# A change to a kernel

A Trainium2 kernel in raw Bass for eight cores. Each change is traced through the code before it is run; then its result is given, and at the end why.

## The inputs

From the reference program:

~~~python
D_MODEL = 2048
BATCH = 32
SEQ = 256
DEPTH = 1
DEC_BATCH = 2
DEC_SEQ = 1024
PAST_LEN = 256
GRID_W = 64
D_SSM = 1024
SSM_CH = 16
SSM_GROUPS = D_SSM // SSM_CH
SSM_STATE = 64
N_HEADS = 8
N_KV_HEADS = 2
HEAD_DIM = 128
Q_PER_KV = N_HEADS // N_KV_HEADS
D_ATTN = N_HEADS * HEAD_DIM
D_KV = N_KV_HEADS * HEAD_DIM
WINDOW = 128
BLOCK = 128
D_FF = 5632
CONV_WIDTH = 3
ROPE_THETA = 10000.0
EPS = 1e-6
NEG_INF = -1e30
IN_COLS = D_SSM + D_ATTN + 2 * D_KV + 2 * D_MODEL
def setup_inputs(seed: int = 0) -> dict:
    key = jax.random.key(seed)
    ks = jax.random.split(key, 32)
    nrm = jax.random.normal
    f32 = jnp.float32
    L = DEPTH
    lam_im_base = math.pi * jnp.arange(SSM_STATE, dtype=f32)
    return {
        'x_prompt': nrm(ks[0], (BATCH, SEQ, D_MODEL), f32),
        'x_sample': nrm(ks[1], (DEC_BATCH, DEC_SEQ, D_MODEL), f32),
        'cache_k': nrm(ks[2], (DEC_BATCH, L, PAST_LEN, N_KV_HEADS, HEAD_DIM), f32),
        'cache_v': nrm(ks[3], (DEC_BATCH, L, PAST_LEN, N_KV_HEADS, HEAD_DIM), f32),
        'state_ssm_re': 0.1 * nrm(ks[4], (DEC_BATCH, L, 2, SSM_GROUPS, SSM_STATE), f32),
        'state_ssm_im': 0.1 * nrm(ks[5], (DEC_BATCH, L, 2, SSM_GROUPS, SSM_STATE), f32),
        'c': nrm(ks[6], (DEC_BATCH, D_MODEL), f32),
        'c_ctx': nrm(ks[7], (D_MODEL,), f32),
        'norm_mix_g': 1.0 + 0.01 * nrm(ks[8], (L, D_MODEL), f32),
        'norm_ffn_g': 1.0 + 0.01 * nrm(ks[9], (L, D_MODEL), f32),
        'w_mod': 0.5 * D_MODEL ** -0.5 * nrm(ks[10], (L, D_MODEL, 6 * D_MODEL), f32),
        'b_mod': 0.01 * nrm(ks[11], (L, 6 * D_MODEL), f32),
        'w_in': D_MODEL ** -0.5 * nrm(ks[12], (L, D_MODEL, IN_COLS), f32),
        'ssm_lambda_re': -0.5 + 0.01 * nrm(ks[13], (L, 2, SSM_GROUPS, SSM_STATE), f32),
        'ssm_lambda_im': lam_im_base + 0.01 * nrm(ks[14], (L, 2, SSM_GROUPS, SSM_STATE), f32),
        'ssm_log_dt': jax.random.uniform(ks[15], (L, 2, SSM_GROUPS), f32,
                                         minval=math.log(1e-3), maxval=math.log(1e-1)),
        'ssm_b_re': (2 * SSM_CH) ** -0.5 * nrm(ks[16], (L, 2, SSM_GROUPS, SSM_STATE, SSM_CH), f32),
        'ssm_b_im': (2 * SSM_CH) ** -0.5 * nrm(ks[17], (L, 2, SSM_GROUPS, SSM_STATE, SSM_CH), f32),
        'ssm_c_re': SSM_STATE ** -0.5 * nrm(ks[18], (L, 2, SSM_GROUPS, SSM_CH, SSM_STATE), f32),
        'ssm_c_im': SSM_STATE ** -0.5 * nrm(ks[19], (L, 2, SSM_GROUPS, SSM_CH, SSM_STATE), f32),
        'ssm_d': nrm(ks[20], (L, D_SSM), f32),
        'w_glu': D_SSM ** -0.5 * nrm(ks[21], (L, D_SSM, D_SSM), f32),
        'attn_sink': 0.5 * nrm(ks[22], (L, N_HEADS), f32),
        'w_ssm_o': D_SSM ** -0.5 * nrm(ks[23], (L, D_SSM, D_MODEL), f32),
        'w_attn_o': D_ATTN ** -0.5 * nrm(ks[24], (L, D_ATTN, D_MODEL), f32),
        'w_out': D_MODEL ** -0.5 * nrm(ks[25], (L, D_MODEL, D_MODEL), f32),
        'w_up': D_MODEL ** -0.5 * nrm(ks[26], (L, D_MODEL, 2 * D_FF), f32),
        'conv_w': CONV_WIDTH ** -0.5 * nrm(ks[27], (L, CONV_WIDTH, 2 * D_FF), f32),
        'conv_b': 0.01 * nrm(ks[28], (L, 2 * D_FF), f32),
        'w_down': D_FF ** -0.5 * nrm(ks[29], (L, D_FF, D_MODEL), f32),
        'final_norm_g': 1.0 + 0.01 * nrm(ks[30], (D_MODEL,), f32),
    }
~~~

## The kernel

This version passes the check below. Parts that the changes do not touch are left out, as marked.

~~~python
import math
import numpy as np
import concourse.bass as bass
import concourse.mybir as mybir
from concourse.bass_utils import run_bass_kernel_spmd
F32 = mybir.dt.float32
BF16 = mybir.dt.bfloat16
ACT = mybir.ActivationFunctionType
ALU = mybir.AluOpType
AX = mybir.AxisListType
NTOK = 1280
NJ = 160
TB = [(0, 480), (480, 480), (960, 320)]
TBF = [(0, 512), (512, 512), (1024, 256)]
D = 2048
DFF = 5632
GC = 8
NG = 64 // GC
SCALE = 128 ** -0.5
EPS = 1e-6
PI = math.pi
IN_SPECS = {
    "xT": (128, 16, NTOK), "cond": (128, 32), "bmod": (128, 96), "gvec": (128, 48),
    "wmod": (48, 128, 16, 256), "wqk": (6, 128, 16, 256), "wu": (4, 128, 16, 256),
    "wgs": (8, 128, 16, 256), "wga": (8, 128, 16, 256), "wglu": (2, 128, 8, 512), "wso": (4, 128, 8, 512),
# ... lines 26 to 32 stand in the diff
    "convw": (128, 3, 88), "convb": (128, 88), "edge": (128, 2, NJ),
}
# ... lines 35 to 41 stand in the diff
NSLAB = _at
class Book:
    def __init__(self, nc, value, place):
# ... lines 45 to 47 left out
        self.place = place
# ... lines 49 to 54 left out
    def done(self, name, *keys, by=1):
        n = self.now[name] = self.now.get(name, 0) + by
        for k in keys:
            self.value[name, k] = n
        return self.sem(name), by
    def at(self, name, key):
        return self.sem(name), self.value.get((name, key), 1 if self.first else None)
class Banks:
    def __init__(self, book, psum, ids):
        self.book = book
        self.psum = psum
        self.ids = ids
        self.n = 0
        self.held = {}
    def take(self, e, name, key):
        i = self.ids[self.n % len(self.ids)]
        self.n += 1
        if i in self.held:
            e.wait_ge(*self.book.at(*self.held[i]))
        self.held[i] = (name, key)
        self.book.place[name, key] = i
        return self.psum[:, i * 512:(i + 1) * 512]
    def cleared(self, e, banks):
        for i in banks:
            if i in self.held:
                e.wait_ge(*self.book.at(*self.held[i]))
    def of(self, name, key):
        i = self.book.place.get((name, key), 0)
        return self.psum[:, i * 512:(i + 1) * 512]
def emit(nc, value, place):
    book = Book(nc, value, place)
    done, at = book.done, book.at
    din = {k: nc.dram_tensor(k, list(s), F32, kind="ExternalInput").ap() for k, s in IN_SPECS.items()}
    dout = {k: nc.dram_tensor(k, list(s), F32, kind="ExternalOutput").ap() for k, s in OUT_SPECS.items()}
    def scr(name, shape, dt=F32):
        return nc.dram_tensor(name, list(shape), dt).ap()
# ... lines 91 to 96 left out
    slab_T = scr("slab_T", [2, NG, 128, NSLAB])
    base0 = (nc.sbuf_base + 31) // 32 * 32
    cur = [base0]
    def tile(name, n, dt=F32):
        t = nc.alloc_sbuf_tensor_at(name, [128, n], dt, offset=cur[0]).ap()
        cur[0] += (n * (4 if dt == F32 else 2) + 31) // 32 * 32
        assert cur[0] <= 229344, (name, cur[0])
        return t
    psum = nc.alloc_psum_tensor("psum", [128, 4096], F32).ap()
    psum_b = psum.bitcast(BF16)
    ring = Banks(book, psum, [4, 5, 6, 7])
    wring = Banks(book, psum, [0, 1, 2, 3])
    def bank(i):
        return psum[:, i * 512:(i + 1) * 512]
# ... lines 111 to 117 left out
    def const(name, as_name, dt=F32):
        return tile(as_name, int(np.prod(IN_SPECS[name][1:])), dt)
    psw_f = const("psw", "psw_f")
    mmask = const("mmask", "mmask_f")
    cond_f = const("cond", "cond_f")
    bmod = const("bmod", "bmod_f")
    gvec = const("gvec", "gvec_f")
    sgn = const("sgn", "sgn_f")
# ... lines 126 to 129 left out
    modv = tile("modv", 192)
    a1 = tile("a1", 32)
    a2 = tile("a2", 32)
    NS = 4
    WB = cur[0]
    wbuf = [tile("wbuf%d" % i, 4096, BF16) for i in range(NS)]
    XM = cur[0]
    xm3 = tile("xm", 16 * NTOK, BF16).rearrange("p (k t) -> p k t", k=16)
    BASE = cur[0]
    scv = scb.rearrange("p (k c) -> p k c", c=2)
    modv3 = modv.rearrange("p (c t) -> p c t", t=2)
    a1v = a1.rearrange("p (k t) -> p k t", t=2)
    a2v = a2.rearrange("p (k t) -> p k t", t=2)
    gv = gvec.rearrange("p (a k) -> p a k", a=3)
    sh1 = modv3[:, 0:16, :]
# ... lines 145 to 147 left out
    sg_p = sgn[:, 0:1]
    mmask3 = mmask.rearrange("p (d n) -> p d n", d=2)
    def ij(t):
        return t.rearrange("p (i j) -> p i j", j=NJ)
    def part_a(t):
# ... lines 153 to 159 stand in the diff
        worder.append((nm, b))
        fills += [(nm, m, ti) for m in (2 * b, 2 * b + 1) for ti in range(3)]
        for _ in range(1 + i % 2 if i < 20 else 1):
# ... lines 163 to 167 left out
    n_mix = len(worder)
    worder += [("wglu", b) for b in range(2)]
    for b in range(4):
        worder += [("wso", b), ("wao", b)]
# ... lines 172 to 192 stand in the diff
                e.wait_ge(*at("pe_lin", ("w", "wupa", 20)))
            if b == 1:
                e.wait_ge(*at("pe_lin", ("w", "wupb", 20)))
            if b == 2:
                e.wait_ge(*at("pe_lin", ("w", "wupa", 21)))
            if b >= NDS:
                e.wait_ge(*at("pe_lin", ("w", "wdown", b - NDS)))
            e.dma_start(out=wd[b % NDS], in_=din["wdown"][b].rearrange("p k n -> p (k n)")).then_inc(*done("wd%d" % (b % NDS), b, by=16))
    def arrive(e, who, p):
        e.drain().then_inc(*done("stage_" + who, p))
    def meet(e, p):
# ... lines 204 to 232 stand in the diff
    vT = tile("vT", 2 * NTOK, BF16)
    U = tile("U", 64 * NJ, BF16)
# ... lines 235 to 241 stand in the diff
    PBst = tile("PBst", GC * 128, BF16)
    PBsw = tile("PBsw", GC * 128, BF16)
    Wst = tile("Wst", GC * 128, BF16)
# ... lines 245 to 257 left out
    s2 = tile("s2", GC * NJ)
    tsel = tile("tsel", GC * 5)
    zt_at = cur[0]
# ... lines 261 to 267 stand in the diff
    h0 = h0_t.rearrange("p (d g) -> p d g", d=2)
    bm = bm_t.rearrange("p (d j) -> p d j", d=2)
    hfin4 = hfin.rearrange("p (d g q) -> p d g q", d=2, g=64)
    cur[0] = BASE + 2 * NTOK * 2
# ... lines 272 to 292 left out
    cur[0] = XM
    msrc = tile("msrc", 16 * NTOK, BF16).rearrange("p (k t) -> p k t", k=16)
    cur[0] = BASE + 2 * NTOK * 2 + 2 * 8 * NTOK * 2
# ... lines 296 to 298 left out
    cur[0] = END - 2 * NST * 480 * 4 - 4 * NTOK * 4 - 2 * NTOK * 2
    sqs = [tile("sqs%d" % i, NTOK) for i in range(2)]
    rt = tile("rt", NTOK)
# ... lines 302 to 308 left out
        cur[0] = END - 2 * NST * 480 * 4 - 4 * NTOK * 4 - 2 * NTOK * 2 - (m + 1) * NTOK * 4
# ... lines 310 to 312 left out
    cur[0] = XM
# ... lines 314 to 322 left out
    NDS = 3
    cur[0] = WB
# ... lines 325 to 330 left out
        cur[0] = row_at[m]
        x2.append(tile("x2_%d" % m, NTOK))
    cur[0] = row_at[11] + NTOK * 4
    fsq = tile("fsq", 480, BF16)
    cur[0] = BASE + NTOK * 4
# ... lines 336 to 385 stand in the diff
            e.wait_ge(*at("n1_pe", bi - 1))
        e.activation(out=sq_t.rearrange("p (k t) -> p k t", k=16), in_=x3[:, :, bi * 320:(bi + 1) * 320], func=ACT.Square).then_inc(
# ... lines 388 to 428 stand in the diff
        rn = S["rn"].rearrange("p (k g) -> p k g", k=8)
        if d == 0:
            e.wait_ge(*at("const0", "all"))
        else:
            e.wait_ge(*at("pre_dve", (0, "end")))
        e.activation(out=S["dt"], in_=ssmp[:, d, 2, :], func=ACT.Exp).then_inc(*done("pre_act", (d, "dt")))
        e.wait_ge(*at("pre_dve", (d, "mg")))
        for k in range(9):
            e.activation(out=rp[:, k, :], in_=S["mg"], func=ACT.Exp, scale=float(k)).then_inc(*done("pre_act", (d, "rp")))
        for k in range(8):
            e.activation(out=rn[:, k, :], in_=S["mg"], func=ACT.Exp, scale=-float(k)).then_inc(*done("pre_act", (d, "rn_")))
        e.activation(out=S["s"], in_=S["th"], func=ACT.Sin, scale=1.0 / 64).then_inc(*done("pre_act", (d, "s")))
        e.activation(out=S["c"], in_=S["th"], func=ACT.Sin, scale=1.0 / 64, bias=PI / 2).then_inc(*done("pre_act", (d, "c"), (d, "rn")))
    def dve_pre(e, d):
        S = pre
        n = [0]
        def after():
            if n[0]:
                e.wait_ge(*at("pre_dve", (d, n[0])))
            n[0] += 1
            return done("pre_dve", (d, n[0]), (d, "end"))
        def tt(out, in0, in1, op):
            s = after()
            e.tensor_tensor(out=out, in0=in0, in1=in1, op=op).then_inc(*s)
        def stt(out, in0, scalar, in1, op0, op1):
            s = after()
            e.scalar_tensor_tensor(out=out, in0=in0, scalar=scalar, in1=in1, op0=op0, op1=op1).then_inc(*s)
        def beside(out, in0, in1, op):
            n[0] += 1
            e.tensor_tensor(out=out, in0=in0, in1=in1, op=op).then_inc(*done("pre_dve", (d, n[0]), (d, "end")))
        def scaled(out, in0, scalar, op):
            s = after()
            e.tensor_scalar(out=out, in0=in0, scalar1=scalar, scalar2=None, op0=op).then_inc(*s)
        def copy(out, in_):
            s = after()
            e.tensor_copy(out=out, in_=in_).then_inc(*s)
# ... lines 465 to 471 left out
        def rows(nm, k):
            return S[nm].rearrange("p (k g) -> p k g", k=k)
        lamre, lamim = ssmp[:, d, 0, :], ssmp[:, d, 1, :]
        e.wait_ge(*at("pre_act", (d, "dt")))
# ... lines 476 to 478 left out
        e.wait_ge(*at("pre_act", (d, "c")))
        for it in range(6):
            tt(S["ta"], S["c"], S["c"], ALU.mult)
            beside(S["tb"], S["s"], S["s"], ALU.mult)
            stt(S["s"], S["c"], 2.0, S["s"], ALU.mult, ALU.mult)
            tt(S["c"], S["ta"], S["tb"], ALU.subtract)
# ... lines 485 to 491 stand in the diff
            s = after()
            e.memset(zero[:, 0, :], 0.0).then_inc(*s)
        copy(pc[:, 1, :], S["c"])
        copy(ps_[:, 1, :], S["s"])
# ... lines 496 to 507 left out
        copy(Rc[:, 1, :], Pc[:, 16, :])
        copy(Rs[:, 1, :], Ps[:, 16, :])
        doublings(Rc, Rs, 9)
        rp, rn = rows("rp", 9), rows("rn", 8)
# ... lines 512 to 539 stand in the diff
        tt(S["ta"], lamre, lamre, ALU.mult)
        beside(S["tb"], lamim, lamim, ALU.mult)
        tt(S["ta"], S["ta"], S["tb"], ALU.add)
        s = after()
        e.reciprocal(out=S["inv"], in_=S["ta"]).then_inc(*s)
        tt(S["ta"], S["nre"], lamre, ALU.mult)
        beside(S["tb"], S["nim"], lamim, ALU.mult)
        tt(S["ta"], S["ta"], S["tb"], ALU.add)
        tt(S["fre"], S["ta"], S["inv"], ALU.mult)
        tt(S["ta"], S["nim"], lamre, ALU.mult)
# ... lines 550 to 567 stand in the diff
    SEL = (slice(31, NJ, 32), slice(0, NJ, 32))
    def v3g(t):
# ... lines 570 to 585 left out
    def pe_fills(e, n):
        for nm, m, ti in next_fills("pe", n):
            if nm == "wmod":
                ps = ring.take(e, "ev_act", (nm, m, ti))
                e.wait_ge(*at(wsem(nm, m), (nm, m)))
                wv = weights(nm, m, 16)
# ... lines 592 to 598 left out
            b, mi = m // 2, m % 2
            if mi == 0 and ti == 0:
                e.wait_ge(*at(wsem(nm, b), (nm, b)))
            wv = weights(nm, b, 16)
            ps = ring.take(e, "ev_act", (nm, m, ti))
# ... lines 604 to 609 left out
    def act_fills(e, n):
        for nm, m, ti in next_fills("act", n):
            ps = ring.of("ev_act", (nm, m, ti))
# ... lines 613 to 629 left out
        for nm, m, ti in next_fills("sp", n):
# ... lines 631 to 646 left out
    def pe_u(e, m):
        b, mi = m // 2, m % 2
        if mi == 0:
            e.wait_ge(*at(wsem("wu", b), ("wu", b)))
        wv = weights("wu", b, 16)
        for ti, (t0, n_) in enumerate(TB):
            ps = ring.take(e, "ev_act", ("wu", m, ti))
            for k in range(16):
                if m == 0 and ti == 0:
                    e.wait_ge(*at("xm_dve" if k % 2 == 0 else "xm_act", k))
                mm = e.matmul(ps[:, :n_], lhsT=wv[:, k, mi * 128:(mi + 1) * 128], rhs=xm3[:, k, t0:t0 + n_], start=(k == 0), stop=(k == 15))
            if mi == 1 and ti == 2:
                mm.then_inc(*done("pe_lin", ("wu", m, ti), ("w", "wu", b)))
            else:
                mm.then_inc(*done("pe_lin", ("wu", m, ti)))
    def act_u(e, m):
        for ti, (t0, n_) in enumerate(TB):
            e.wait_ge(*at("pe_lin", ("wu", m, ti)))
            if m >= 2 and ti == 0:
                e.wait_ge(*at("st_u%d" % (m % 2), m - 2))
            e.activation(out=um[m % 2][:, t0:t0 + n_], in_=ring.of("ev_act", ("wu", m, ti))[:, :n_], func=ACT.Identity).then_inc(
                *done("ev_act", ("wu", m, ti)))
    def sp_u(e, m):
        e.wait_ge(*at("ev_act", ("wu", m, 2)))
        e.dma_start(out=u_T[m * 128:(m + 1) * 128, :], in_=um[m % 2]).then_inc(*done("st_u%d" % (m % 2), m, by=16))
    def sp_u_back(e, m):
        src = u_T[m * 128:(m + 1) * 128, :].rearrange("(g c) (s j) -> s c g j", g=GC, s=8)
        e.wait_ge(*at("st_u%d" % (m % 2), m))
        for s in range(8):
            e.dma_start(out=U3[s * 16:(s + 1) * 16, m * GC:(m + 1) * GC, :], in_=src[s]).then_inc(*done("ld_u%d" % m, "all", by=16))
    def sp_slab(e, r):
        gc, d = rounds[r]
        if r >= 2:
# ... lines 680 to 686 stand in the diff
            e.dma_start(out=t, in_=flat(nm)).then_inc(*done("const1", "all", by=16))
    def dve_x(e, r):
        gc, d = rounds[r]
        sl, cs = slabs[r % 2], cslab[r % 2]
        shape = [128, GC, 8, 16]
        e.wait_ge(*at("ld_s%d" % (r % 2), r))
        def outer(w, to, X, L1, Y, L2):
            x, l1 = X.unsqueeze(2).broadcast_to(shape), slab_part(sl, L1).unsqueeze(3).broadcast_to(shape)
            y, l2 = Y.unsqueeze(2).broadcast_to(shape), slab_part(sl, L2).unsqueeze(3).broadcast_to(shape)
            o1 = s1[:, 0:1024].rearrange("p (g s c) -> p g s c", g=GC, s=8)
            o2 = s2[:, 0:1024].rearrange("p (g s c) -> p g s c", g=GC, s=8)
            e.tensor_tensor(out=o1, in0=x, in1=l1, op=ALU.mult).then_inc(*done("ss_dve", (w, "x", r)))
            e.tensor_tensor(out=o2, in0=y, in1=l2, op=ALU.mult).then_inc(*done("ss_dve", (w, "y", r)))
            e.wait_ge(*at("ss_dve", (w, "y", r)))
            e.tensor_tensor(out=to, in0=s1[:, 0:1024], in1=s2[:, 0:1024], op=ALU.subtract).then_inc(*done("ss_dve", (w, r)))
        if r >= 1:
# ... lines 703 to 713 stand in the diff
        mk = mmask3[:, d, :].unsqueeze(1).broadcast_to([128, 4, 128])
        if r >= 3:
# ... lines 716 to 720 left out
    def dve_tables(e, r):
        sl = slabs[r % 2]
# ... lines 723 to 734 left out
        e.tensor_tensor(out=v(s1), in0=coarse("ca"), in1=fine("cb"), op=ALU.mult)
        e.tensor_tensor(out=v(s2), in0=coarse("sa"), in1=fine("sb"), op=ALU.mult).then_inc(*done("ss_dve", ("t1", r)))
# ... lines 737 to 739 left out
        e.tensor_tensor(out=v(s1), in0=coarse("ca"), in1=fine("sb"), op=ALU.mult)
        e.tensor_tensor(out=v(s2), in0=coarse("sa"), in1=fine("cb"), op=ALU.mult).then_inc(*done("ss_dve", ("t2", r)))
        e.wait_ge(*at("ss_dve", ("t2", r)))
        e.tensor_tensor(out=sinT, in0=s1, in1=s2, op=ALU.add).then_inc(*done("ss_dve", ("sin", r), ("tab", r)))
    def act_rho(e, r):
        gc, d = rounds[r]
# ... lines 746 to 797 left out
        gc, d = rounds[r]
# ... lines 799 to 810 left out
        sl = slice(lo * NJ, hi * NJ)
# ... lines 812 to 822 left out
        gc, d = rounds[r]
# ... lines 824 to 845 left out
    def pe_sel(e, r):
        gc, d = rounds[r]
        ps = ring.take(e, "ss_dve", ("sel", r))
        e.wait_ge(*at("ss_dve", ("scan", r)))
        e.matmul(ps[:, 0:GC * 5], lhsT=psw_f, rhs=vj(Vd)[:, :, SEL[d]], start=True, stop=True).then_inc(*done("ss_pe", ("sel", r)))
    def dve_sel(e, r):
        gc, d = rounds[r]
# ... lines 853 to 861 left out
    def pe_y(e, gc, t):
        lo, hi = TRIO[t]
        r = 2 * gc
        ps = ring.take(e, "ss_act", ("y", gc, t))
# ... lines 866 to 878 left out
        mm.then_inc(*done("ss_pe", ("y", gc, t)))
    def act_y(e, gc, t):
        lo, hi = TRIO[t]
        e.wait_ge(*at("ss_pe", ("y", gc, t)))
        if gc >= 1:
            e.wait_ge(*at("st_z", gc - 1))
# ... lines 885 to 887 left out
        e.activation(out=zt[:, lo * NJ:hi * NJ], in_=ring.of("ss_act", ("y", gc, t))[:, :(hi - lo) * NJ], func=ACT.Gelu).then_inc(
            *done("ss_act", ("y", gc, t)))
    def sp_z(e, gc):
        to = z_T[gc * 128:(gc + 1) * 128, :].rearrange("(g c) (i j) -> i c g j", g=GC, i=8)
        e.wait_ge(*at("ss_act", ("y", gc, 2)))
# ... lines 893 to 914 stand in the diff
                pe_y(e, r // 2 - 1, 0)
                pe_fills(e, 1)
# ... lines 917 to 939 left out
                pe_m(e, r + 1)
            pe_fills(e, 1)
# ... lines 942 to 959 stand in the diff
            act_fills(e, 1)
            if r >= 2 and r % 2 == 0:
# ... lines 962 to 1032 left out
        for nm, t in (("ropeC", ropeC), ("ropeS", ropeS), ("sink", sink)):
# ... lines 1034 to 1156 left out
        cs = chunks(t)
# ... lines 1158 to 1179 left out
        e.reciprocal(out=stat[t % 6][:, 2:3], in_=stat[t % 6][:, 1:2]).then_inc(*done("at_dve", ("rec", t)))
# ... lines 1181 to 1294 left out
        for i, (nm, m, ti) in enumerate(gtiles):
# ... lines 1296 to 1299 left out
        for j, (nm, m, ti) in enumerate(mtiles):
# ... lines 1301 to 1314 left out
        for nm, t in (("convw", convw), ("convb", convb), ("edge", edge)):
# ... lines 1316 to 1326 left out
        for j, (nm, m, ti) in enumerate(mtiles):
# ... lines 1328 to 1341 left out
        for ci, part in ((0, part_a), (1, part_b)):
# ... lines 1343 to 1381 left out
        for ti, (t0, n) in enumerate(TB):
# ... lines 1383 to 1391 left out
        for ti, (t0, n) in enumerate(TB):
# ... lines 1393 to 1396 left out
        for ti, (t0, n) in enumerate(TB):
# ... lines 1398 to 1400 left out
        for ti, (t0, n) in enumerate(TB):
# ... lines 1402 to 1421 left out
        e.wait_ge(*at(wsem("wupa", 0), ("wupa", 0)))
        e.wait_ge(*at(wsem("wupb", 0), ("wupb", 0)))
        wv = {"a": weights("wupa", 0, 16), "b": weights("wupb", 0, 16)}
# ... lines 1425 to 1433 left out
            e.wait_ge(*at(wsem("wupa", b), ("wupa", b)))
# ... lines 1435 to 1441 left out
                        e.wait_ge(*at(wsem("wupb", b), ("wupb", b)))
# ... lines 1443 to 1492 left out
        dring.held[i] = ("up_dve", ("r", 43, "a"))
    dring.held[4] = ("up_dve", ("r", 43, "b"))
# ... lines 1495 to 1536 left out
        t0, n = TB[ti]
# ... lines 1538 to 1552 left out
    def pe_final(e):
        for ti, (t0, n) in enumerate(TB):
            ps = dring.take(e, "nf_act", ("rt", ti))
# ... lines 1556 to 1558 left out
        for ti, (t0, n) in enumerate(TB):
# ... lines 1560 to 1562 left out
        for ti, (t0, n) in enumerate(TB):
# ... lines 1564 to 1570 left out
    def step(e, who, p):
        arrive(e, who, p)
        meet(e, p)
# ... lines 1574 to 1589 left out
        ring.ids = list(range(8))
# ... lines 1591 to 1595 left out
    def act(e):
        e.wait_ge(*at("const0", "all"))
        e.activation(out=scb, in_=cond_f, func=ACT.Silu).then_inc(*done("scb", "all"))
        act_pre(e, 0)
        act_norm1(e, 0)
        act_norm1(e, 1)
# ... lines 1602 to 1609 stand in the diff
        step(e, "act", 2)
        act_merge(e)
# ... lines 1612 to 1615 left out
    def dve(e):
        e.memset(ones_b, 1.0).then_inc(*done("ones", "all"))
        dve_pre(e, 0)
        dve_norm1(e, 0)
        dve_norm1(e, 1)
# ... lines 1621 to 1628 stand in the diff
        dve_att(e)
        step(e, "dve", 2)
# ... lines 1631 to 1649 left out
def build():
    value, place = {}, {}
# ... lines 1652 to 1662 left out
def kernel(x_prompt, x_sample, cache_k, cache_v, state_ssm_re, state_ssm_im, c, c_ctx,
# ... lines 1664 to 1669 left out
    shared = {}
# ... lines 1671 to 1689 left out
    psw = np.zeros((128, 128), np.float32)
# ... lines 1691 to 1693 left out
    shared["psw"] = psw
    sidx = np.arange(128) // 16
    shared["mmask"] = np.stack([(sidx[None, :] >= sidx[:, None]), (sidx[:, None] >= sidx[None, :])], axis=1).astype(np.float32)
# ... lines 1697 to 1704 stand in the diff
    for d in range(2):
        ssmp[:, d, 0, :] = dup(lre[d])
        ssmp[:, d, 1, :] = dup(lim[d])
# ... lines 1708 to 1724 stand in the diff
    shared["sgn"] = sg
    shared["dvec"] = np.ascontiguousarray(np.tile(f(ssm_d)[0].reshape(64, 16).T, (8, 1)))
    shared["sink"] = np.ascontiguousarray(np.broadcast_to(f(attn_sink)[0][None, :], (128, 8)))
# ... lines 1728 to 1730 left out
    T = 1024
    row = np.repeat(np.arange(T // 64, dtype=np.float32), 64)
    col = np.tile(np.arange(64, dtype=np.float32), T // 64)
    inv = (10000.0 ** (-np.arange(32, dtype=np.float32) / 32)).astype(np.float32)
# ... lines 1735 to 1746 left out
    for core in range(8):
        m = dict(shared)
        if core < 6:
            xa = x_prompt[5 * core:5 * core + 4].reshape(1024, D)
            xb = x_prompt[5 * core + 4]
            condA = cctx
        else:
            xa = x_sample[core - 6]
            xb = x_prompt[30 + core - 6]
# ... lines 1756 to 1826 left out
        for (sidx_, t0) in seqs:
# ... lines 1828 to 1836 left out
~~~

## The check

Each version is built for the chip and then run in the instruction-level simulator with its race detector on. The run must end, and the outputs must be finite and agree with the reference within bounds. A version can fail by a data race, a semaphore race, a deadlock, NaN or inf, wrong values, a read of memory that it has not written, or a refusal by the build. The simulator fills memory that was never written with NaN and refuses most reads of bytes that still belong to an earlier tile.

## Change 1, to the kernel above

~~~diff
--- before.py
+++ after.py
@@ -26,7 +26,7 @@
     "wao": (4, 128, 8, 512), "wout": (8, 128, 16, 256), "wupa": (22, 128, 16, 256), "wupb": (22, 128, 16, 256),
     "wdown": (32, 128, 22, 128),
     "ident": (128, 128), "psw": (128, 128), "mmask": (128, 2, 128),
-    "ssmp": (128, 2, 3, 64), "h0": (128, 2, 64), "ssmb": (2, 128, 2, 1024), "ssmc": (NG, 2, 128, 2 * GC * 16),
+    "ssmp": (128, 2, 3, 64), "h0": (128, 2, 64), "ssmbc": (NG, 2, 128, 4 * GC * 16),
     "sgn": (128, 2), "dvec": (128, 64), "bm": (128, 2, NJ),
     "ropeC": (128, NTOK), "ropeS": (128, NTOK), "ckT": (128, 2, 256), "cv": (128, 2, 256),
     "mask": (128, 8, 640), "sink": (128, 8),
@@ -35,7 +35,7 @@
 OUT_SPECS = {"yT": (128, 16, NTOK), "kTo": (256, NTOK), "vTo": (256, NTOK), "hfin": (128, 2, 64, 5)}
 SLAB = {}
 _at = 0
-for _nm, _n in (("L7re", 8), ("L7imS", 8), ("LCreS", 8), ("LCim", 8), ("Ba", 16), ("Bb", 16), ("cb", 16), ("sb", 16), ("ca", 10),
+for _nm, _n in (("L7re", 8), ("L7imS", 8), ("LCreS", 8), ("LCim", 8), ("cb", 16), ("sb", 16), ("ca", 10),
                 ("sa", 10), ("rho", 1)):
     SLAB[_nm] = (_at, _n)
     _at += _n * GC
@@ -153,7 +153,9 @@
         return ij(t)[:, :, 0:128]
     def part_b(t):
         return ij(t)[:, :, 128:NJ]
-    worder = [("wmod", b) for b in range(16)] + [("wu", b) for b in range(4)]
+    worder = [("wmod", b) for p in range(8) for b in (p, 8 + p)]
+    worder.insert(8, ("wu", 0))
+    worder += [("wu", b) for b in range(1, 4)]
     fills = []
     nmod = 16
     for i, (nm, b) in enumerate([("wqk", b) for b in range(6)] + [("wgs", b) for b in range(8)] + [("wga", b) for b in range(8)]):
@@ -172,21 +174,25 @@
     worder += [("wout", b) for b in range(8)]
     for b in range(22):
         worder += [("wupa", b), ("wupb", b)]
-    windex = {w: i for i, w in enumerate(worder)}
-    assert [windex[w] % NS for w in (("wupa", 20), ("wupb", 20), ("wupa", 21), ("wupb", 21))] == [0, 1, 2, 3]
+    wslot, wprev, last = {}, {}, {}
+    for i, w in enumerate(worder):
+        wslot[w] = i % NS if i >= 17 else 3 if w[0] == "wu" else (i - (i > 8)) % 3
+        wprev[w] = last.get(wslot[w])
+        last[wslot[w]] = w
+    assert [wslot[w] for w in (("wupa", 20), ("wupb", 20), ("wupa", 21), ("wupb", 21))] == [0, 1, 2, 3]
     def weights(nm, b, k):
         n = int(np.prod(IN_SPECS[nm][2:]))
-        return wbuf[windex[nm, b] % NS][:, :n].rearrange("p (k n) -> p k n", k=k)
+        return wbuf[wslot[nm, b]][:, :n].rearrange("p (k n) -> p k n", k=k)
     def wsem(nm, b):
-        return "w%d" % (windex[nm, b] % NS)
+        return "w%d" % wslot[nm, b]
     def pool_weights(e, lo, hi):
         for i in range(lo, hi):
             nm, b = worder[i]
             n = int(np.prod(IN_SPECS[nm][2:]))
-            if i >= NS:
-                e.wait_ge(*at("pe_lin", ("w",) + worder[i - NS]))
-            e.dma_start(out=wbuf[i % NS][:, :n], in_=din[nm][b].rearrange("p k n -> p (k n)")).then_inc(
-                *done("w%d" % (i % NS), (nm, b), by=16))
+            if wprev[nm, b]:
+                e.wait_ge(*at("pe_lin", ("w",) + wprev[nm, b]))
+            e.dma_start(out=wbuf[wslot[nm, b]][:, :n], in_=din[nm][b].rearrange("p k n -> p (k n)")).then_inc(
+                *done(wsem(nm, b), (nm, b), by=16))
     def pool_wdown(e):
         for b in range(32):
             if b == 0:
@@ -204,29 +210,23 @@
         for who in ("pe", "act", "dve", "sp"):
             e.wait_ge(*at("stage_" + who, p))
     cur[0] = XM
-    ssmb_t = tile("ssmb_f", 2048)
-    pre = {nm: tile("pre_" + nm, 64) for nm in ("dt", "th", "mg", "c", "s", "inv", "nre", "nim", "fre", "fim", "ta", "tb", "tc")}
-    for nm, n in (("pc", 9), ("ps", 9), ("rp", 9), ("rn", 8), ("Rc", 10), ("Rs", 10), ("t1", 16), ("t2", 16)):
+    pre = {nm: tile("pre_" + nm, 64) for nm in ("dt", "th", "mg", "c", "s", "inv", "nre", "nim", "fre", "fim", "ta", "tb")}
+    for nm, n in (("pc", 9), ("ps", 9), ("rp", 9), ("rn", 8), ("Rc", 10), ("Rs", 10), ("t1", 8), ("t2", 8), ("Pc", 17), ("Ps", 17)):
         pre[nm] = tile("pre_" + nm, n * 64)
+    sq_t = tile("sq_t", 16 * 320, BF16)
     assert cur[0] <= BASE
     cur[0] = BASE
     x_t = tile("x_t", 16 * NTOK)
-    PS = tile("PS", NG * NSLAB)
-    sq_t = tile("sq_t", 16 * 320, BF16)
-    for nm, n in (("Pc", 17), ("Ps", 17)):
-        pre[nm] = tile("pre_" + nm, n * 64)
-    rt_t = tile("rt_t", 320)
-    rs_t = tile("rs_t", 320)
-    ssmp_t = const("ssmp", "ssmp_f")
+    PS = [tile("PS%d" % d, NG * NSLAB) for d in range(2)]
+    start_end = cur[0]
     x3 = x_t.rearrange("p (k t) -> p k t", k=16)
-    ssmp = ssmp_t.rearrange("p (d a g) -> p d a g", d=2, a=3)
-    PS3 = PS.rearrange("p (q n) -> p q n", q=NG)
+    PS3 = [t.rearrange("p (q n) -> p q n", q=NG) for t in PS]
     def slab_part(t, nm):
         o, n = SLAB[nm]
         return t[:, o:o + n * GC].rearrange("p (g n) -> p g n", n=n)
-    def all_slabs(nm):
+    def all_slabs(d, nm):
         o, n = SLAB[nm]
-        return PS3[:, :, o:o + n * GC].rearrange("p q (g n) -> p q g n", n=n)
+        return PS3[d][:, :, o:o + n * GC].rearrange("p q (g n) -> p q g n", n=n)
     def by_gc(t):
         return t.rearrange("p (q g) -> p q g", g=GC)
     cur[0] = BASE
@@ -235,7 +235,7 @@
     NSG = 5
     stage = [tile("stage%d" % i, 480) for i in range(NSG)]
     slabs = [tile("slab%d" % i, NSLAB) for i in range(2)]
-    cslab = [tile("cslab%d" % i, 2 * GC * 16) for i in range(2)]
+    cslab = [tile("cslab%d" % i, 4 * GC * 16) for i in range(2)]
     h0_t = const("h0", "h0_f")
     bm_t = const("bm", "bm_f")
     dvec = const("dvec", "dvec_f")
@@ -261,7 +261,12 @@
     zt = tile("zt", GC * NJ)
     cur[0] = zt_at
     um = [tile("um%d" % i, NTOK, BF16) for i in range(2)]
+    assert start_end <= zt_at
     hfin_at = cur[0]
+    rt_t = tile("rt_t", 320)
+    ssmp_t = const("ssmp", "ssmp_f")
+    ssmp = ssmp_t.rearrange("p (d a g) -> p d a g", d=2, a=3)
+    cur[0] = hfin_at
     hfin = tile("hfin_t", 2 * 64 * 5)
     vT3 = vT.rearrange("p (h t) -> p h t", h=2)
     U3 = U.rearrange("p (g j) -> p g j", j=NJ)
@@ -336,50 +341,86 @@
     frt = tile("frt", NTOK)
     frs = tile("frs", NTOK)
     fsq_b = tile("fsq_b", NTOK, BF16)
-    CONST0 = (("cond", cond_f), ("bmod", bmod), ("gvec", gvec), ("sgn", sgn), ("ssmp", ssmp_t), ("psw", psw_f), ("mmask", mmask))
+    CONST0 = (("ssmp", ssmp_t), ("cond", cond_f), ("sgn", sgn), ("bmod", bmod), ("gvec", gvec), ("psw", psw_f), ("mmask", mmask))
     def sp_start(e):
         for nm, t in CONST0:
             e.dma_start(out=t, in_=flat(nm)).then_inc(*done("const0", "all", by=16))
         for bi in range(4):
             e.dma_start(out=x3[:, :, bi * 320:(bi + 1) * 320], in_=din["xT"][:, :, bi * 320:(bi + 1) * 320]).then_inc(
                 *done("ld_x0%d" % bi, "x", by=16))
-            if bi == 1:
-                e.dma_start(out=ssmb_t, in_=din["ssmb"][0].rearrange("p a n -> p (a n)")).then_inc(*done("ld_b", 0, by=16))
+        for b in (14, 7, 15):
+            e.wait_ge(*at(wsem("wmod", b), ("wmod", b)))
         for d in range(2):
             e.wait_ge(*at("pre_dve", (d, "end")))
-            e.dma_start(out=slab_T[d].rearrange("q p n -> p q n"), in_=PS3).then_inc(*done("st_slab", d, by=16))
-            if d == 0:
-                e.dma_start(out=ssmb_t, in_=din["ssmb"][1].rearrange("p a n -> p (a n)")).then_inc(*done("ld_b", 1, by=16))
-        e.wait_ge(*at("st_slab", 1))
+            e.dma_start(out=slab_T[d].rearrange("q p n -> p q n"), in_=PS3[d]).then_inc(*done("st_slab", "all", by=16))
+        e.wait_ge(*at("st_slab", "all"))
     def pool_consts(e):
         e.dma_start(out=ident_b, in_=din["ident"]).then_inc(*done("const_b", "all", by=16))
         e.dma_start(out=psw_b, in_=din["psw"]).then_inc(*done("const_b", "all", by=16))
-    psm = bank(0)
-    def pe_mod_a(e, b):
-        if b == 0:
+        e.wait_ge(*at("ld_x02", "x"))
+    def pair_bank(p):
+        return bank(7 if p % 2 else 0)
+    def pe_pair(e, p):
+        if p == 0:
             e.wait_ge(*at("scb", "all"))
-        e.wait_ge(*at(wsem("wmod", b), ("wmod", b)))
-        wv = weights("wmod", b, 16)
-        for mi in range(2):
-            ci = b * 2 + mi
-            for k in range(16):
-                mm = e.matmul(psm[:, ci * 2:ci * 2 + 2], lhsT=wv[:, k, mi * 128:(mi + 1) * 128], rhs=scv[:, k, :],
-                              start=(k == 0), stop=(k == 15))
-        mm.then_inc(*done("pe_lin", ("w", "wmod", b)))
+        if p >= 2:
+            e.wait_ge(*at("modv", p - 2))
+        for h, b in enumerate((p, 8 + p)):
+            e.wait_ge(*at(wsem("wmod", b), ("wmod", b)))
+            wv = weights("wmod", b, 16)
+            for mi in range(2):
+                c0 = h * 4 + mi * 2
+                for k in range(16):
+                    mm = e.matmul(pair_bank(p)[:, c0:c0 + 2], lhsT=wv[:, k, mi * 128:(mi + 1) * 128], rhs=scv[:, k, :],
+                                  start=(k == 0), stop=(k == 15))
+            mm.then_inc(*done("pe_lin", ("w", "wmod", b)))
+    nring = Banks(book, psum, [1, 2])
     def pe_norm1(e, bi):
         if bi == 0:
             e.wait_ge(*at("ones", "all"))
         sq3 = sq_t.rearrange("p (k t) -> p k t", k=16)
-        ps = ring.take(e, "n1_act", ("rt", bi))
+        ps = nring.take(e, "n1_act", ("rt", bi))
         e.wait_ge(*at("n1_act", ("sq", bi)))
         for k in range(16):
             mm = e.matmul(ps[:, :320], lhsT=ones_b, rhs=sq3[:, k, :], start=(k == 0), stop=(k == 15))
         mm.then_inc(*done("n1_pe", bi))
+    def u_bank(m, ti):
+        return 1 + 3 * m + ti
+    def pe_u_rows(e, p):
+        if p == 0:
+            nring.cleared(e, (1, 2))
+            e.wait_ge(*at(wsem("wu", 0), ("wu", 0)))
+        wv = weights("wu", 0, 16)
+        for k in (2 * p, 2 * p + 1):
+            e.wait_ge(*at("xm_dve" if k % 2 == 0 else "xm_act", k))
+            for m in range(2):
+                for ti, (t0, n) in enumerate(TB):
+                    mm = e.matmul(bank(u_bank(m, ti))[:, :n], lhsT=wv[:, k, m * 128:(m + 1) * 128], rhs=xm3[:, k, t0:t0 + n],
+                                  start=(k == 0), stop=(k == 15))
+                    if k == 15 and m == 1 and ti == 2:
+                        mm.then_inc(*done("pe_lin", ("wu", m, ti), ("w", "wu", 0)))
+                    elif k == 15:
+                        mm.then_inc(*done("pe_lin", ("wu", m, ti)))
     def pe_start(e):
-        for b in range(16):
-            pe_mod_a(e, b)
-            if b in (4, 6, 10, 12):
-                pe_norm1(e, (4, 6, 10, 12).index(b))
+        pe_norm1(e, 0)
+        pe_norm1(e, 1)
+        pe_pair(e, 0)
+        pe_pair(e, 1)
+        pe_norm1(e, 2)
+        pe_norm1(e, 3)
+        for p in range(2, 7):
+            pe_pair(e, p)
+        for p in range(6):
+            pe_u_rows(e, p)
+        pe_pair(e, 7)
+        pe_u_rows(e, 6)
+        pe_u_rows(e, 7)
+        for m in range(2):
+            for ti in range(3):
+                (wring, ring)[m].held[u_bank(m, ti)] = ("ev_act", ("wu", m, ti))
+                place["ev_act", ("wu", m, ti)] = u_bank(m, ti)
+        wring.held[0] = ("modv", 6)
+        ring.held[7] = ("modv", 7)
     def act_norm1(e, bi):
         e.wait_ge(*at("ld_x0%d" % bi, "x"))
         if bi >= 1:
@@ -388,41 +429,54 @@
             *done("n1_act", ("sq", bi)))
         e.wait_ge(*at("n1_pe", bi))
         if bi >= 1:
-            e.wait_ge(*at("n1_dve", ("rstd", bi - 1)))
-        e.activation(out=rt_t, in_=ring.of("n1_act", ("rt", bi))[:, :320], func=ACT.Sqrt, scale=1.0 / D, bias=EPS).then_inc(
+            e.wait_ge(*at("n1_dve", ("xn", bi - 1)))
+        e.activation(out=rt_t, in_=nring.of("n1_act", ("rt", bi))[:, :320], func=ACT.Ln, scale=1.0 / D, bias=EPS).then_inc(
             *done("n1_act", ("rt", bi)))
+        e.wait_ge(*at("n1_act", ("rt", bi)))
+        e.activation(out=rt_t, in_=rt_t, func=ACT.Exp, scale=-0.5).then_inc(*done("n1_act", ("rstd", bi)))
     def dve_norm1(e, bi):
         xb = x3[:, :, bi * 320:(bi + 1) * 320]
-        e.wait_ge(*at("n1_act", ("rt", bi)))
-        if bi >= 1:
-            e.wait_ge(*at("n1_dve", ("xn", bi - 1)))
-        e.reciprocal(out=rs_t, in_=rt_t).then_inc(*done("n1_dve", ("rstd", bi)))
-        e.wait_ge(*at("n1_dve", ("rstd", bi)))
-        e.tensor_tensor(out=xb, in0=xb, in1=rs_t.unsqueeze(1).broadcast_to([128, 16, 320]), op=ALU.mult).then_inc(*done("n1_dve", ("xn", bi)))
-    def dve_modv_a(e):
-        e.wait_ge(*at("const0", "all"))
-        e.wait_ge(*at("pe_lin", ("w", "wmod", 15)))
-        e.tensor_tensor(out=modv3[:, 0:32, :], in0=psm[:, 0:64].rearrange("p (c t) -> p c t", t=2),
-                        in1=bmod[:, 0:32].unsqueeze(2).broadcast_to([128, 32, 2]), op=ALU.add).then_inc(*done("modv", "A"))
-        e.wait_ge(*at("modv", "A"))
-        dve_gain(e, a1v, 16, 0, "A")
+        e.wait_ge(*at("n1_act", ("rstd", bi)))
+        e.tensor_tensor(out=xb, in0=xb, in1=rt_t.unsqueeze(1).broadcast_to([128, 16, 320]), op=ALU.mult).then_inc(*done("n1_dve", ("xn", bi)))
+    def act_pair(e, p):
+        e.wait_ge(*at("pe_lin", ("w", "wmod", 8 + p)))
+        for h in range(2):
+            for mi in range(2):
+                ci = 16 * h + 2 * p + mi
+                c0 = h * 4 + mi * 2
+                e.activation(out=modv3[:, ci, :], in_=pair_bank(p)[:, c0:c0 + 2], func=ACT.Identity, bias=bmod[:, ci:ci + 1]).then_inc(
+                    *done("modv", p))
+    def dve_pair(e, p):
+        k = 2 * p
+        e.wait_ge(*at("modv", p))
+        e.scalar_tensor_tensor(out=a1v[:, k:k + 2, :], in0=modv3[:, 16 + k:18 + k, :], scalar=1.0,
+                               in1=gv[:, 0, k:k + 2].unsqueeze(2).broadcast_to([128, 2, 2]), op0=ALU.add, op1=ALU.mult).then_inc(
+            *done("gain", ("A", p)))
     def dve_gain(e, av, sc0, gi, part):
         e.tensor_scalar(out=av, in0=modv3[:, sc0:sc0 + 16, :], scalar1=1.0, scalar2=None, op0=ALU.add).then_inc(*done("gain", (part, 0)))
         e.wait_ge(*at("gain", (part, 0)))
         e.tensor_tensor(out=av, in0=av, in1=gv[:, gi, :].unsqueeze(2).broadcast_to([128, 16, 2]), op=ALU.mult).then_inc(*done("gain", (part, 1)))
-    def dve_apply1(e):
-        e.wait_ge(*at("gain", ("A", 1)))
-        e.wait_ge(*at("pre_act", (1, "rn")))
-        for k in range(0, 16, 2):
-            for ci, part in ((0, part_a), (1, part_b)):
-                e.tensor_scalar(out=part(xm3[:, k, :]), in0=part(x3[:, k, :]), scalar1=a1v[:, k, ci:ci + 1], scalar2=sh1[:, k, ci:ci + 1],
-                                op0=ALU.mult, op1=ALU.add).then_inc(*done("xm_dve", k))
-    def act_apply1(e):
-        e.wait_ge(*at("gain", ("A", 1)))
-        for k in range(1, 16, 2):
-            for ci, part in ((0, part_a), (1, part_b)):
-                e.activation(out=part(xm3[:, k, :]), in_=part(x3[:, k, :]), func=ACT.Identity, scale=a1v[:, k, ci:ci + 1],
-                             bias=sh1[:, k, ci:ci + 1]).then_inc(*done("xm_act", k))
+    def dve_apply1(e, p):
+        k = 2 * p
+        if p == 0:
+            e.wait_ge(*at("pre_act", (1, "rn")))
+            e.wait_ge(*at("pre_dve", (1, "end")))
+            e.wait_ge(*at("n1_pe", 3))
+            e.wait_ge(*at("n1_dve", ("xn", 3)))
+        e.wait_ge(*at("gain", ("A", p)))
+        for ci, part in ((0, part_a), (1, part_b)):
+            e.tensor_scalar(out=part(xm3[:, k, :]), in0=part(x3[:, k, :]), scalar1=a1v[:, k, ci:ci + 1], scalar2=sh1[:, k, ci:ci + 1],
+                            op0=ALU.mult, op1=ALU.add).then_inc(*done("xm_dve", k))
+    def act_apply1(e, p):
+        k = 2 * p + 1
+        if p == 0:
+            e.wait_ge(*at("pre_dve", (1, "end")))
+            e.wait_ge(*at("n1_pe", 3))
+            e.wait_ge(*at("n1_dve", ("xn", 3)))
+        e.wait_ge(*at("gain", ("A", p)))
+        for ci, part in ((0, part_a), (1, part_b)):
+            e.activation(out=part(xm3[:, k, :]), in_=part(x3[:, k, :]), func=ACT.Identity, scale=a1v[:, k, ci:ci + 1],
+                         bias=sh1[:, k, ci:ci + 1]).then_inc(*done("xm_act", k))
     def act_pre(e, d):
         S = pre
         rp = S["rp"].rearrange("p (k g) -> p k g", k=9)
@@ -485,7 +539,7 @@
         pc, ps_ = rows("pc", 9), rows("ps", 9)
         Pc, Ps = rows("Pc", 17), rows("Ps", 17)
         Rc, Rs = rows("Rc", 10), rows("Rs", 10)
-        t1, t2 = rows("t1", 16), rows("t2", 16)
+        t1, t2 = rows("t1", 8), rows("t2", 8)
         for one, zero in ((pc, ps_), (Pc, Ps), (Rc, Rs)):
             s = after()
             e.memset(one[:, 0, :], 1.0).then_inc(*s)
@@ -512,28 +566,25 @@
         def by_s(t):
             t = t[:, 7::-1, :] if d == 0 else t[:, 0:8, :]
             return t.rearrange("p k (q g) -> p q g k", g=GC)
-        if d == 1:
-            e.wait_ge(*at("st_slab", 0))
-        tt(all_slabs("L7re"), by_s(rp), by_s(pc), ALU.mult)
-        for nm, by, sc, of_ in (("L7imS", rp, sg_p, ps_), ("LCreS", rn, sg_p, pc), ("LCim", rn, -1.0, ps_)):
+        for nm, by, sc, of_ in (("LCreS", rn, sg_p, pc), ("LCim", rn, -1.0, ps_)):
             n[0] += 1
-            e.scalar_tensor_tensor(out=all_slabs(nm), in0=by_s(by), scalar=sc, in1=by_s(of_), op0=ALU.mult, op1=ALU.mult).then_inc(
+            e.scalar_tensor_tensor(out=all_slabs(d, nm), in0=by_s(by), scalar=sc, in1=by_s(of_), op0=ALU.mult, op1=ALU.mult).then_inc(
                 *done("pre_dve", (d, n[0]), (d, "end")))
-        copy(all_slabs("rho")[:, :, :, 0], by_gc(rp[:, 8, :]))
+        copy(all_slabs(d, "rho")[:, :, :, 0], by_gc(rp[:, 8, :]))
         def by_n(t):
             return t.rearrange("p k (q g) -> p q g k", g=GC)
         if d == 0:
-            copy(all_slabs("cb"), by_n(Pc[:, 1:17, :]))
-            copy(all_slabs("sb"), by_n(Ps[:, 1:17, :]))
-            copy(all_slabs("ca"), by_n(Rc))
-            copy(all_slabs("sa"), by_n(Rs))
+            copy(all_slabs(d, "cb"), by_n(Pc[:, 1:17, :]))
+            copy(all_slabs(d, "sb"), by_n(Ps[:, 1:17, :]))
+            copy(all_slabs(d, "ca"), by_n(Rc))
+            copy(all_slabs(d, "sa"), by_n(Rs))
         else:
-            copy(all_slabs("cb"), by_n(Pc[:, 0:16, :]))
-            scaled(all_slabs("sb"), by_n(Ps[:, 0:16, :]), -1.0, ALU.mult)
-            copy(all_slabs("ca")[:, :, :, 0:9], by_n(Rc[:, 8::-1, :]))
-            copy(all_slabs("ca")[:, :, :, 9], by_gc(Rc[:, 1, :]))
-            copy(all_slabs("sa")[:, :, :, 0:9], by_n(Rs[:, 8::-1, :]))
-            scaled(all_slabs("sa")[:, :, :, 9], by_gc(Rs[:, 1, :]), -1.0, ALU.mult)
+            copy(all_slabs(d, "cb"), by_n(Pc[:, 0:16, :]))
+            scaled(all_slabs(d, "sb"), by_n(Ps[:, 0:16, :]), -1.0, ALU.mult)
+            copy(all_slabs(d, "ca")[:, :, :, 0:9], by_n(Rc[:, 8::-1, :]))
+            copy(all_slabs(d, "ca")[:, :, :, 9], by_gc(Rc[:, 1, :]))
+            copy(all_slabs(d, "sa")[:, :, :, 0:9], by_n(Rs[:, 8::-1, :]))
+            scaled(all_slabs(d, "sa")[:, :, :, 9], by_gc(Rs[:, 1, :]), -1.0, ALU.mult)
         tt(S["nre"], rp[:, 1, :], pc[:, 1, :], ALU.mult)
         scaled(S["nre"], S["nre"], -1.0, ALU.add)
         tt(S["nim"], rp[:, 1, :], ps_[:, 1, :], ALU.mult)
@@ -550,18 +601,19 @@
         beside(S["tb"], S["nre"], lamim, ALU.mult)
         tt(S["ta"], S["ta"], S["tb"], ALU.subtract)
         tt(S["fim"], S["ta"], S["inv"], ALU.mult)
-        bsrc = ssmb_t.rearrange("p (a q g c) -> p a q g c", a=2, q=NG, g=GC)
-        freb = by_gc(S["fre"]).unsqueeze(3).broadcast_to([128, NG, GC, 16])
-        fimb = by_gc(S["fim"]).unsqueeze(3).broadcast_to([128, NG, GC, 16])
-        tA = S["t1"].rearrange("p (q g c) -> p q g c", q=NG, g=GC)
-        tB = S["t2"].rearrange("p (q g c) -> p q g c", q=NG, g=GC)
-        e.wait_ge(*at("ld_b", d))
-        tt(tA, bsrc[:, 0], freb, ALU.mult)
-        stt(tB, bsrc[:, 1], sg_p, fimb, ALU.mult, ALU.mult)
-        tt(all_slabs("Ba"), tA, tB, ALU.subtract)
-        tt(tA, bsrc[:, 1], freb, ALU.mult)
-        stt(tB, bsrc[:, 0], sg_p, fimb, ALU.mult, ALU.mult)
-        tt(all_slabs("Bb"), tA, tB, ALU.add)
+        P1, P2 = Pc[:, 0:8, :], Ps[:, 0:8, :]
+        def eight(t):
+            return t.unsqueeze(1).broadcast_to([128, 8, 64])
+        scaled(S["ta"], S["fre"], sg_p, ALU.mult)
+        scaled(S["tb"], S["fim"], sg_p, ALU.mult)
+        tt(P1, rp[:, 0:8, :], pc[:, 0:8, :], ALU.mult)
+        beside(P2, rp[:, 0:8, :], ps_[:, 0:8, :], ALU.mult)
+        tt(t1, P1, eight(S["fre"]), ALU.mult)
+        beside(t2, P2, eight(S["fim"]), ALU.mult)
+        tt(all_slabs(d, "L7re"), by_s(t1), by_s(t2), ALU.subtract)
+        tt(t1, P1, eight(S["tb"]), ALU.mult)
+        beside(t2, P2, eight(S["ta"]), ALU.mult)
+        tt(all_slabs(d, "L7imS"), by_s(t1), by_s(t2), ALU.add)
     rounds = [(gc, d) for gc in range(NG) for d in range(2)]
     NR = len(rounds)
     TRIO = [(0, 3), (3, 6), (6, 8)]
@@ -680,7 +732,7 @@
             e.wait_ge(*at("ss_dve", ("tab", r - 2)))
             e.wait_ge(*at("ss_act", ("rho", r - 2)))
         e.dma_start(out=slabs[r % 2], in_=slab_T[d, gc]).then_inc(*done("ld_s%d" % (r % 2), r, by=16))
-        e.dma_start(out=cslab[r % 2], in_=din["ssmc"][gc, d]).then_inc(*done("ld_s%d" % (r % 2), r, by=16))
+        e.dma_start(out=cslab[r % 2], in_=din["ssmbc"][gc, d]).then_inc(*done("ld_s%d" % (r % 2), r, by=16))
     CONST1 = (("h0", h0_t), ("bm", bm_t), ("dvec", dvec))
     def sp_mix_consts(e):
         for nm, t in CONST1:
@@ -703,11 +755,11 @@
             e.wait_ge(*at("ss_dve", ("tab", r - 1)))
             e.wait_ge(*at("ss_pe", ("M", r - 1, 1)))
             e.wait_ge(*at("ss_pe", ("Wst", r - 1, 1)))
-        outer("PB", PBst, slab_part(sl, "Ba"), "L7re", slab_part(sl, "Bb"), "L7imS")
+        ba, bb, ca, cb = (cs[:, i * 128:(i + 1) * 128].rearrange("p (g c) -> p g c", c=16) for i in range(4))
+        outer("PB", PBst, ba, "L7re", bb, "L7imS")
         e.wait_ge(*at("ss_dve", ("PB", r)))
         if r >= 4:
             e.wait_ge(*at("ss_pe", ("y", rounds[r - 4][0], 2)))
-        ca, cb = cs[:, 0:128].rearrange("p (g c) -> p g c", c=16), cs[:, 128:256].rearrange("p (g c) -> p g c", c=16)
         outer("PC", PCst[r % 4], ca, "LCreS", cb, "LCim")
     def dve_mask(e, r):
         gc, d = rounds[r]
@@ -893,22 +945,20 @@
         for i in range(8):
             e.dma_start(out=to[i], in_=vj(zt)[i * 16:(i + 1) * 16, :, :]).then_inc(*done("st_z", gc, by=16))
     def pe_mix(e):
-        pe_u(e, 0)
-        pe_u(e, 1)
+        pe_u(e, 2)
+        pe_u(e, 3)
         meet(e, 0)
+        pe_u(e, 4)
         pe_swap(e, "B", PBst, 0)
-        pe_u(e, 2)
+        pe_u(e, 5)
         pe_turn(e, "st", PBst, 0)
-        pe_u(e, 3)
         pe_swap(e, "C", PCst[0], 0)
-        pe_u(e, 4)
+        pe_u(e, 6)
         pe_turn(e, "sw", PBsw, 0)
-        pe_u(e, 5)
         pe_m(e, 0)
+        pe_u(e, 7)
         pe_wu(e, 0, 0)
         pe_wu(e, 0, 1)
-        pe_u(e, 6)
-        pe_u(e, 7)
         for r in range(NR):
             pe_fills(e, 1)
             if r >= 2 and r % 2 == 0:
@@ -942,18 +992,16 @@
         for t in range(3):
             pe_y(e, NG - 1, t)
     def act_mix(e):
-        act_u(e, 0)
+        act_u(e, 2)
+        act_u(e, 3)
         act_rho(e, 0)
-        act_u(e, 1)
+        act_u(e, 4)
         act_swap(e, "B", PBsw, 1.0, 0)
-        act_u(e, 2)
+        act_u(e, 5)
         act_turn(e, "st", Wst, 0)
-        act_u(e, 3)
         act_swap(e, "C", PCsw[0], -1.0, 0)
-        act_u(e, 4)
+        act_u(e, 6)
         act_turn(e, "sw", Wsw, 0)
-        act_u(e, 5)
-        act_u(e, 6)
         act_u(e, 7)
         act_diag(e, 0)
         for r in range(NR):
@@ -1602,8 +1650,15 @@
         act_pre(e, 1)
         act_norm1(e, 2)
         act_norm1(e, 3)
-        act_apply1(e)
-        step(e, "act", 0)
+        for p in range(8):
+            act_pair(e, p)
+            if p >= 5:
+                for q in ((0, 1, 2), (3, 4, 5), (6, 7))[p - 5]:
+                    act_apply1(e, q)
+        arrive(e, "act", 0)
+        act_u(e, 0)
+        act_u(e, 1)
+        meet(e, 0)
         act_mix(e)
         step(e, "act", 1)
         act_att(e)
@@ -1621,8 +1676,9 @@
         dve_pre(e, 1)
         dve_norm1(e, 2)
         dve_norm1(e, 3)
-        dve_modv_a(e)
-        dve_apply1(e)
+        for p in range(8):
+            dve_pair(e, p)
+            dve_apply1(e, p)
         step(e, "dve", 0)
         dve_mix(e)
         step(e, "dve", 1)
@@ -1697,8 +1753,7 @@
     dup = lambda a: np.concatenate([a.T, a.T], axis=0)
     ssmp = np.zeros((128, 2, 3, 64), np.float32)
     h0 = np.zeros((8, 128, 2, 64), np.float32)
-    ssmb = np.zeros((2, 128, 2, 1024), np.float32)
-    ssmc = np.zeros((NG, 2, 128, 2, GC * 16), np.float32)
+    ssmbc = np.zeros((NG, 2, 128, 4, GC * 16), np.float32)
     lre, lim, ldt = f(ssm_lambda_re)[0], f(ssm_lambda_im)[0], f(ssm_log_dt)[0]
     bre, bim, cre, cim = f(ssm_b_re)[0], f(ssm_b_im)[0], f(ssm_c_re)[0], f(ssm_c_im)[0]
     sre, sim = f(state_ssm_re), f(state_ssm_im)
@@ -1708,17 +1763,14 @@
         ssmp[:, d, 2, :] = np.broadcast_to(ldt[d][None, :], (128, 64))
         br = bre[d].transpose(1, 0, 2).reshape(64, 1024)
         bi = bim[d].transpose(1, 0, 2).reshape(64, 1024)
-        ssmb[d, :, 0] = np.concatenate([br, bi], 0)
-        ssmb[d, :, 1] = np.concatenate([bi, br], 0)
         cr = cre[d].transpose(2, 0, 1).reshape(64, 1024)
         ci_ = cim[d].transpose(2, 0, 1).reshape(64, 1024)
-        for a, cc in enumerate((np.concatenate([cr, ci_], 0), np.concatenate([ci_, cr], 0))):
-            ssmc[:, d, :, a, :] = cc.reshape(128, NG, GC * 16).transpose(1, 0, 2)
+        for a, cc in enumerate((np.concatenate([br, bi], 0), np.concatenate([bi, br], 0), np.concatenate([cr, ci_], 0), np.concatenate([ci_, cr], 0))):
+            ssmbc[:, d, :, a, :] = cc.reshape(128, NG, GC * 16).transpose(1, 0, 2)
         for b in range(2):
             h0[6 + b, :, d, :] = np.concatenate([sre[b, 0, d].T, sim[b, 0, d].T], 0)
     shared["ssmp"] = ssmp
-    shared["ssmb"] = ssmb
-    shared["ssmc"] = ssmc.reshape(NG, 2, 128, 2 * GC * 16)
+    shared["ssmbc"] = ssmbc.reshape(NG, 2, 128, 4 * GC * 16)
     sg = np.ones((128, 2), np.float32)
     sg[64:, 0] = -1.0
     sg[:64, 1] = -1.0
~~~

### Trace

1. Hunks in order.
- `IN_SPECS`, `SLAB`: `ssmb`/`ssmc` merge into `ssmbc`; `Ba`, `Bb` leave the slab.
- `worder`, `wslot`, `wprev`: wmod in pairs, `wu` 0 at index 8, three slots for wmod.
- Start tiles: `sq_t`, `Pc`, `Ps` move to XM; `PS` becomes two tiles; `rt_t`, `ssmp_t` move to `hfin_at`; `t1`, `t2` shrink; `tc`, `rs_t`, `ssmb_t` go.
- `cslab` doubles.
- `sp_start`, `pool_consts`: new waits, one `st_slab` key.
- `pe_pair` (banks 0, 7), `nring` (1, 2), `pe_u_rows` (1 to 6), `held` and `place` set by hand.
- Norm by Ln then Exp; `act_pair`, `dve_pair`, applies per pair.
- `dve_pre`: factor f folded into `L7re`, `L7imS`.
- `pe_mix`, `act_mix`, `act`, `dve` reordered; host arrays.

2. Weight slots. Indices 0 to 7 (wmod 0,8,1,9,2,10,3,11) use slots 0,1,2,0,1,2,0,1. Index 8 (`wu` 0) uses slot 3. Indices 9 to 16 (wmod 4,12,5,13,6,14,7,15) use 2,0,1,2,0,1,2,0. Indices 17, 18, 19 use 1, 2, 3, with predecessors wmod 14, wmod 7 and `wu` 0. Each load waits for `pe_lin` of its `wprev`, so two loads of one slot semaphore are never in flight together. The SP waits for wmod 14, 7 and 15 on w1, w2, w0 name values that those loads reach first; later increments only exceed them. No ambiguous wait results.

3. Could the queues lock? PE runs norms 0, 1, pairs 0, 1, norms 2, 3, pairs 2 to 6, rows 0 to 5, pair 7, rows 6, 7. ACT runs pairs 0 to 5, applies 0 to 2, pair 6, applies 3 to 5, pair 7, applies 6, 7. Rows 5 need `xm_act` 11, from apply 5, before ACT blocks on pair 7. PE pair 7 needs `modv` 5 and wmod 15, whose slot 0 was released by wmod 6 in pair 6. Rows 6 and 7 then need applies 6 and 7, after pair 7. DVE needs only `modv` p for its own pair. SP's wait for wmod 15 hangs on pair 6 only. No cycle.

4. The norm. ACT writes `sq_t`, PE sums it, Ln writes `rt_t`, `e.wait_ge(*at("n1_act", ("rt", bi)))` precedes the in-place Exp, and DVE waits for `rstd`. For bi = 1 to 3 the Ln waits for `xn` bi-1, the last DVE read of `rt_t`. exp(-0.5 ln v) equals the reciprocal root, and v is at least EPS. The bank at bi = 2 is 1 again, held by `("rt", 0)`, which is the Ln that reads it.

5. PSUM. Pairs alternate banks 0 and 7; pair 2 waits for `modv` 0, pair 7 for `modv` 5. The four groups of a pair follow one another, so a `start` that clears the bank's written bits harms no open group; the Trainium skill's PSUM page says only bits are cleared, not data. Rows keep six groups open, but `u_bank` gives 1,2,3 and 4,5,6, one group per bank. `nring.cleared(e, (1, 2))` covers Ln of blocks 2 and 3 first. Afterwards all eight banks are held by their readers, and `place` gives `act_u` the right bank.

6. Handoff into `pe_mix`. `pe_u(2)` takes 4, 5, 6, waiting for `act_u(1)`, which ACT now issues before its `meet`. `pe_u(3)` takes 7 (`modv` 7), 4, 5 and waits for `act_u(2)`, after ACT's barrier. PE's arrival line is left out, but the old `pe_u(1)` likewise waited for `act_u(0)` behind ACT's barrier, so arrival precedes `pe_mix`. The later u, swap and turn orders agree on PE and ACT.

7. Overlays. XM: twelve 256-byte tiles are 3072; 105 rows of 256 are 26880; `sq_t` is 10240; total 40192 against 40960. It fits. xm covers all this: DVE waits for `pre_act` (1, "rn"), `pre_dve` (1, "end"), `n1_pe` 3 and `xn` 3; ACT waits for the last three, and its own reads precede `pre_dve` end because DVE waits for (1, "c").

8. `act_u(0)` writes `um` after arrival but before the barrier. Does that hit live start data? `x_t` plus both `PS` end at `start_end`, 81920 + 2 x 21760 = 125440 above BASE, and the assert keeps that below `zt_at`. `um` takes 5120 bytes, ending at `hfin_at` where `rt_t` begins. It touches neither. The assert's right side includes unprinted tiles, so that sum cannot be formed.

9. `dve_pre` lost the waiting `tt(all_slabs("L7re") ...)`. The following LCreS and LCim operations do not wait. Is `pc` settled? Between its doublings and here stand `copy(Rc[:, 1, :], ...)` and the R doublings; the copies call `after()`, waiting for everything before. `rn` is covered by the (d, "c") wait. Their outputs are fresh parts of `PS[d]`. The first copy after them waits. Closed.

10. `P1` and `P2` overwrite rows 0 to 7 of `Pc`, `Ps` after the cb/sb copies; the chain waits for these. At d = 1 they are refilled from the memsets, behind (1, "dt"), which ACT issues after (0, "end"). `t1` with 8 rows suffices for doubling to 17: the largest step is 8 rows. The doubling body and any use of `tc` are left out.

11. Algebra. Formerly PB = (B1 fre - sg B2 fim)P - (B2 fre + sg B1 fim) sg Q. With sg squared 1, B1 gets P fre - Q fim, and B2 times sg(P fim + Q fre) is subtracted. New `L7re` is the first; `L7imS` is P1 `tb` + P2 `ta`, with `ta` = sg fre and `tb` = sg fim. They agree, and `by_s` applies the same reversal.

12. Host layout: `ssmbc[:, d, :, a, :]` takes (8, 128, 128), and `cs` is cut into four 128-column parts in order B1, B2, C1, C2. The column order g, c matches the groups-by-channel reshape. Both loads count toward `ld_s` r before use.

13. modv and gain. Four ACT writes per pair bring `modv` to 4(p+1); columns 2p, 2p+1, 16+2p, 17+2p match `dve_pair`. ACT's read of `sh1`, its own write, is ordered through `gain` (A, p), which DVE gave after `modv` p. The Trainium skill's VectorE page denies that program order makes a read after write safe; here DVE waits for the gain too. `bmod` and `gvec` arrive under `const0`, awaited by ACT and reaching DVE through `pre_act`.

14. Forecast: nothing traced fails. The riskiest access is `act_u(0)` writing `um` ahead of the barrier, closed by `assert start_end <= zt_at` and the placement of `rt_t` at `hfin_at`. Remaining doubt lies in unprinted lines, mainly the space sum.

Verdict before the run: it passes the check (chance of passing: 83 in 100).

### Result

The version passed the check. It also gave the right result on a Trainium2 chip.

## Why change 1 passed

A near version deadlocked:

~~~text
DeadlockException: Deadlock detected!
simulate(): machine quiescent with 5 timeline(s) still parked — deadlock:
  Core 0: PE waits for DVE, DVE waits for ACT, ACT waits for PE.
  Core 0: PE is stuck at I-1341 (EventSemaphore, just before kernel.py:374): modv (Sem195) is 0 and must be >= 1. DVE I-20822 (TensorTensor, kernel.py:449) would add 1, but comes 4 instructions after I-20818, where DVE is stuck; 7 more instructions would add to it.
[cut]
~~~

From that version to this one (the hunks that bear on the fault; 2 others are left out):

~~~diff
--- before.py
+++ after.py
@@ -408,7 +408,6 @@
         pe_pair(e, 1)
         pe_norm1(e, 2)
-        pe_pair(e, 2)
         pe_norm1(e, 3)
-        for p in range(3, 7):
+        for p in range(2, 7):
             pe_pair(e, p)
         for p in range(6):
~~~

The riskiest place is the order of PE's start. `pe_pair` has `if p >= 2:` wait on `at("modv", p - 2)`, so pair 2 needs `modv` of pair 0. ACT issues `act_pair(e, 0)` only after `act_norm1(e, 3)`, which waits for `n1_pe` 3. In `pe_start`, `pe_norm1(e, 3)` stands before `for p in range(2, 7):`, so that wait can always be met.

The near version issued `pe_pair(e, 2)` before `pe_norm1(e, 3)`. Its message shows PE at `modv` 0, needing 1. DVE's adding TensorTensor, I-20822, comes 4 after I-20818. The near version's DVE code for a pair is not printed. If it begins with two waits, then counting back over them and the multiply of `dve_norm1(3)`, I-20818 is likely the wait for `rstd` of block 3. By the code, ACT owes that value and waits for PE's `n1_pe` 3, which sat behind pair 2; the message as printed says only that ACT waits for PE. The rule comes from the code: queues issue in order, so a waiter must not precede what its producer needs.

Moving the writer to ACT would not have cured this, since ACT's pair 0 also follows its norm 3. That move has its own condition: PE's rows 0 to 5 precede pair 7, and ACT's applies 3 to 5 run before `act_pair(7)`.

The trace in hindsight. The forecast was right. Step 3 comes nearest to deciding it: it prints PE's order with norms 2 and 3 ahead of pair 2, and checks the rows, pair 7 and SP. It does not say that `modv` 0 lies behind ACT's norm 3, the dependence that locked the near version, and step 14 names the `um` write as riskiest instead. Recounted, XM takes 3072 + 26880 + 10240 = 40192 of 40960 bytes, and `x_t` with the two `PS` tiles ends 125440 bytes above BASE. Step 6 (PE's arrival), step 8 (the space below `zt_at`) and step 10 (the doubling body, any use of `tc`) rested on left-out lines. The build and the run settle those doubts for this version.

To carry over. When a change reorders several in-order queues and reuses a bank behind a wait, follow that wait to the instruction that adds to its semaphore, and check that nothing queued ahead of that instruction needs work queued behind the waiter.
